# A change to a kernel

A Trainium2 kernel in Tile for eight cores. Each change is traced through the code before it is run; then its result is given, and at the end why.

## The inputs

From the reference program:

~~~python
D_MODEL = 1024
BATCH = 1
SEQ = 256
DEPTH = 2
DEC_BATCH = 1
DEC_SEQ = 512
PAST_LEN = 128
F32 = jnp.float32
NORM_EPS = 1e-6
HEAD_DIM = 64
ROT_DIM = HEAD_DIM // 4
ROPE_THETA = 500000.0
A_PATTERNS = ((128, 1), (512, 4), (2048, 16))
A_GROUPS = len(A_PATTERNS)
A_HEADS = 6
A_WIDTH = A_HEADS * HEAD_DIM
A_QKV = A_GROUPS * A_WIDTH
B_HEADS = 4
B_HEAD_DIM = 128
B_WIDTH = B_HEADS * B_HEAD_DIM
B_CONV = 3
B_CHUNK = 64
C_HEADS = 4
C_QK_DIM = HEAD_DIM
C_V_DIM = 2 * C_QK_DIM
C_QK_WIDTH = C_HEADS * 2 * C_QK_DIM
C_WIDTH = C_HEADS * C_V_DIM
C_QBLK = 128
N_BRANCH = 3
BRANCH_WIDTH = A_WIDTH + B_WIDTH + C_WIDTH
D_FF = -(-8 * D_MODEL // (3 * 256)) * 256
IN_SPLITS = (A_QKV, A_QKV, A_QKV, B_WIDTH, B_WIDTH, B_WIDTH, 4 * B_HEADS,
             C_QK_WIDTH, C_QK_WIDTH, C_WIDTH, N_BRANCH * D_MODEL)
IN_COLS = sum(IN_SPLITS)
IN_OFFSETS = tuple(int(v) for v in np.cumsum(IN_SPLITS)[:-1])
kernel_name = "hybrid_dilated_mlstm_diffattn_encoder"
def setup_float32(seed: int = 0) -> dict:
    key = jax.random.key(0)
    ks = jax.random.split(key, 24)
    def nrm(k, shape, scale):
        return jax.random.normal(k, shape, F32) * scale
    def gain(k, shape):
        return 1.0 + 0.05 * jax.random.normal(k, shape, F32)
    forget_mask = jnp.array([0.0, 1.0, 0.0, 1.0], F32)[None, :, None]
    forget_init = jnp.linspace(3.0, 6.0, B_HEADS, dtype=F32)[None, None, :]
    return {
        "x_prompt": nrm(ks[0], (BATCH, SEQ, D_MODEL), 1.0),
        "x_sample": nrm(ks[1], (DEC_BATCH, DEC_SEQ, D_MODEL), 1.0),
        "norm1_g": gain(ks[2], (DEPTH, D_MODEL)),
        "w_in": nrm(ks[3], (DEPTH, D_MODEL, IN_COLS), D_MODEL ** -0.5),
        "a_qn_g": gain(ks[4], (DEPTH, HEAD_DIM)),
        "a_kn_g": gain(ks[5], (DEPTH, HEAD_DIM)),
        "b_conv_w": nrm(ks[6], (DEPTH, B_CONV, B_WIDTH), B_CONV ** -0.5),
        "b_conv_b": nrm(ks[7], (DEPTH, B_WIDTH), 0.02),
        "b_wq": nrm(ks[8], (DEPTH, B_HEADS, B_HEAD_DIM, B_HEAD_DIM), B_HEAD_DIM ** -0.5),
        "b_wk": nrm(ks[9], (DEPTH, B_HEADS, B_HEAD_DIM, B_HEAD_DIM), B_HEAD_DIM ** -0.5),
        "b_gate_bias": nrm(ks[10], (DEPTH, 4, B_HEADS), 0.1) + forget_mask * forget_init,
        "b_hn_g": gain(ks[11], (DEPTH, B_WIDTH)),
        "c_qn_g": gain(ks[12], (DEPTH, C_QK_DIM)),
        "c_kn_g": gain(ks[13], (DEPTH, C_QK_DIM)),
        "c_lambda": nrm(ks[14], (DEPTH, 4, C_QK_DIM), 0.1),
        "c_hn_g": gain(ks[15], (DEPTH, C_V_DIM)),
        "w_branch": nrm(ks[16], (DEPTH, BRANCH_WIDTH, D_MODEL), B_WIDTH ** -0.5),
        "w_out": nrm(ks[17], (DEPTH, D_MODEL, D_MODEL), D_MODEL ** -0.5),
        "norm2_g": gain(ks[18], (DEPTH, D_MODEL)),
        "w_ffn_in": nrm(ks[19], (DEPTH, D_MODEL, 2 * D_FF), D_MODEL ** -0.5),
        "w_ffn_out": nrm(ks[20], (DEPTH, D_FF, D_MODEL), D_FF ** -0.5),
    }
def setup_float32(seed=0):
    import zlib
    import numpy as np
    out = dict(_drawn_inputs(seed))
    spreads = {}
    factors = {'a_qn_g': 8.0, 'a_kn_g': 8.0}
    for name, (base, spread) in spreads.items():
        noise = np.random.default_rng([zlib.crc32(name.encode()), seed]).standard_normal(out[name].shape)
        drawn = base * np.exp(spread * noise) if base else spread * noise
        out[name] = jnp.asarray(drawn.astype(out[name].dtype))
    for name, factor in factors.items():
        out[name] = (out[name] * factor).astype(out[name].dtype)
    return out
def setup_inputs():
    return {k: jnp.asarray(v).astype(jnp.bfloat16) for k, v in setup_float32(0).items()}
~~~

## The kernel

This version passes the check below. Parts that the changes do not touch are left out, as marked.

~~~python
import math
import ml_dtypes
import numpy as np
import concourse.bass as bass
from concourse import mybir
BF = mybir.dt.bfloat16
HF = mybir.dt.float16
F32 = mybir.dt.float32
AF = mybir.ActivationFunctionType
ALU = mybir.AluOpType
AX = mybir.AxisListType
EPS = 1e-6
NEG = -1e30
DEPTH = 2
SEC_T1, SEC_T2, SEC_T3, SEC_CQ, SEC_CK, SEC_BC, SEC_BO, SEC_VN, SEC_VC = 0, 128, 256, 384, 512, 640, 768, 896, 1232
NW = 1360
CLAMP = 1e18
def input_shard_spec():
    return {}
def _consts():
    c = {}
    i = np.arange(128)
# ... lines 23 to 50 left out
    C = np.ones((64, 768))
    S = np.zeros((64, 768))
# ... lines 53 to 56 left out
    C = np.concatenate([C, C], 0)
    S = np.concatenate([S, S], 0)
# ... lines 59 to 72 left out
    ch = np.concatenate([c[n] for n in half], 1).astype(np.float16)
# ... lines 74 to 77 left out
    for th in range(2):
        for dr in range(2):
# ... lines 80 to 85 left out
            for sb in range(2):
# ... lines 87 to 89 left out
                ct[th, :, o2 + 1024 + sb * 128 : o2 + 1024 + sb * 128 + 128] = np.where(ok, 0, NEG)
    return cb, ch, offs, cf, ct.astype(ml_dtypes.bfloat16)
def kernel(tc, ins, outs):
    nc = tc.nc
# ... lines 94 to 103 left out
    with ExitStack() as es:
# ... lines 105 to 107 left out
        sp = es.enter_context(tc.sbuf_pool(name="sp", bufs=1))
        wk = es.enter_context(tc.sbuf_pool(name="wk", bufs=2))
        bw = es.enter_context(tc.sbuf_pool(name="bw", bufs=7))
        f2 = es.enter_context(tc.sbuf_pool(name="f2", bufs=6))
        f3 = es.enter_context(tc.sbuf_pool(name="f3", bufs=3))
        t5 = es.enter_context(tc.sbuf_pool(name="t5", bufs=2))
# ... lines 114 to 118 left out
        def PR():
            return pr.tile([128, 512], F32, name="prt")
        def PN():
            return pn.tile([128, 512], F32, name="pnt")
        def PA():
            return pa.tile([128, 512], F32, name="pat")
        def PV():
            return pv_.tile([128, 512], F32, name="pvt")
        CH = ((0, 512), (512, 768))
        cb = sp.tile([128, cb_np.shape[1]], BF, name="cb")
        ch = sp.tile([128, ch_np.shape[1]], HF, name="ch")
        cf = sp.tile([128, 512], F32, name="cf")
        ct = sp.tile([128, 2560], BF, name="ct")
        def K(n):
            o, w = coff[n]
            return (ch if n in ("I", "BLK", "ROT", "CT", "ST") else cb)[:, o : o + w]
        identf, trif, trib, onef = cf[:, 0:128], cf[:, 128:256], cf[:, 256:384], cf[:, 384:512]
        xT = sp.tile([128, 2, 8, 48], F32, name="xT")
        XG = sp.tile([128, 8, 768], HF, name="XG")
        XN = sp.tile([128, 8, 768], HF, name="XN")
        XGf = XG[:].rearrange("p r f -> p (r f)")
        xa = XG.bitcast(BF)[:].rearrange("p r f -> p (r f)").rearrange("p (t c) -> p t c", t=6)
        nc.sync.dma_start(out=ch[:, 0:384], in_=ch_d[:, 0:384])
        for t in (0, 1, 4, 5, 2, 3):
            src = ins["x_sample"][0, t * 128 : t * 128 + 128, :] if t < 4 else ins["x_prompt"][0, (t - 4) * 128 : (t - 3) * 128, :]
            (nc.scalar if t % 2 == 0 else nc.sync).dma_start(out=xa[:, t, :], in_=src)
        rows = sp.tile([32, 128], BF, name="rows")
        rows2 = sp.tile([22, 128], BF, name="rows2")
# ... lines 147 to 149 left out
        for i, a in enumerate(("a_qn_g", "a_kn_g", None, "c_qn_g", "c_kn_g")):
# ... lines 151 to 153 left out
            else:
                q.dma_start(out=rows2[2 * i : 2 * i + 2, :].rearrange("l (r c) -> l r c", r=2), in_=ins[a][:, :].unsqueeze(1).to_broadcast([2, 2, 64]))
        q.dma_start(out=rows2[10:16, :], in_=ins["b_conv_w"][:, :, :].rearrange("l j c -> (l j) c")[:, bass.ds(hh * 128, 128)])
        q.dma_start(out=rows2[16:18, :], in_=ins["b_conv_b"][:, bass.ds(hh * 128, 128)])
        q.dma_start(out=rows2[18:20, :], in_=ins["b_hn_g"][:, bass.ds(hh * 128, 128)])
        q.dma_start(out=rows2[20:22, :], in_=ins["c_hn_g"][:, :])
        grow = sp.tile([128, 2, 16], BF, name="grow")
        lamr = sp.tile([128, 2, 256], BF, name="lamr")
        q.dma_start(out=grow[:].rearrange("p l f -> p (l f)"), in_=ins["b_gate_bias"][:, :, :].rearrange("l a b -> (l a b)").unsqueeze(0).to_broadcast([128, 32]))
        q.dma_start(out=cb[:], in_=cb_d[:, :])
        q.dma_start(out=cf[:], in_=cf_d[:, :])
        q.dma_start(out=lamr[:].rearrange("p l f -> p (l f)"), in_=ins["c_lambda"][:, :, :].rearrange("l a b -> (l a b)").unsqueeze(0).to_broadcast([128, 512]))
        q.dma_start(out=ct[:], in_=ct_d[bass.ds(th, 1), :, :].rearrange("a p f -> (a p) f"))
        prm = sp.tile([128, 56], F32, name="prm")
        ps = PA()
        psb = ps.bitcast(BF)
        ibf = sp.tile([54, 54], BF, name="ibf")
# ... lines 171 to 173 left out
        def n1g(l):
            return prm[:, l * 8 : l * 8 + 8]
        def n2g(l):
            return prm[:, 16 + l * 8 : 24 + l * 8]
        def gcol(l, i):
            return prm[:, 32 + 2 * i + l : 33 + 2 * i + l]
        def bcf(l, i):
            o = (42 + 3 * l + i) if i < 3 else {3: 48, 4: 50, 5: 52, 6: 54}[i] + l
            return prm[:, o : o + 1]
        epsc = sp.tile([128, 4], F32, name="epsc")
        nc.vector.memset(epsc[:, 0:1], EPS)
        nc.vector.memset(epsc[:, 1:2], -math.log(8.0))
        nc.vector.memset(epsc[0:64, 2:3], -math.log(8.0))
        nc.vector.memset(epsc[64:128, 2:3], 0.0)
        nc.vector.memset(epsc[:, 3:4], 0.0)
        eps = epsc[:, 0:1]
        lam = sp.tile([128, 2], F32, name="lam")
        chg = sp.tile([128, 2], F32, name="chg")
        nc.scalar.preload_act_table_set("natural_log_exp_and_others")
        wi = wp.tile([128, 8, NW], BF, name="wi")
        wbq = wp.tile([128, 2, 128], BF, name="wbq")
        rg = es.enter_context(tc.sbuf_pool(name="rg", bufs=7))
        def chunk():
            return rg.tile([128, 4096], BF, name="ring")
        def load_in(l):
            W = ins["w_in"][l].rearrange("(k p) c -> p k c", p=128)
            def ld(dst, off, n, base):
                nc.sync.dma_start(out=wi[:, :, dst : dst + n], in_=W[:, :, bass.ds(base + off, n)])
            def small():
                nc.sync.dma_start(out=wbq[:, 0, :], in_=ins["b_wq"][l, bass.ds(hh, 1), :, :].rearrange("a d e -> (a d) e"))
                nc.sync.dma_start(out=wbq[:, 1, :], in_=ins["b_wk"][l, bass.ds(hh, 1), :, :].rearrange("a d e -> (a d) e"))
# ... lines 205 to 209 left out
            if l == 0:
                small()
                nc.sync.dma_start(out=ch[:, 384:1920], in_=ch_d[:, 384:1920])
            ld(SEC_T1, ah * 64, 64, 0)
            ld(SEC_T1 + 64, ah * 64, 64, 384)
# ... lines 215 to 226 left out
        def load_gate(l, hold=None):
            W = ins["w_in"][l].rearrange("(k p) c -> p k c", p=128)
            for j in range(6):
                t = chunk()
                v = t[:].rearrange("p (k c) -> p k c", k=8)
                d = nc.sync.dma_start(out=v, in_=W[:, :, 6544 + j * 512 : 6544 + j * 512 + 512])
                if hold is not None:
                    tc.add_manual_dep(d.ins, hold, mybir.DependencyInfo(mybir.DependencyClass.Sync, mybir.DependencyReason.DATA), reason="hold")
                wts["g", j] = v
        def load_branch(l):
            Wb = ins["w_branch"][l]
            V = Wb[0:384, :].rearrange("(k p) c -> p k c", p=128)
# ... lines 239 to 243 left out
            V = Wb[384:1408, :].rearrange("(k p) c -> p k c", p=128)
# ... lines 245 to 250 left out
        def load_out(l):
            V = ins["w_out"][l].rearrange("(k p) c -> p k c", p=128)
            for j in range(2):
                t = chunk()
                v = t[:].rearrange("p (k c) -> p k c", c=1024)
                nc.sync.dma_start(out=v, in_=V[:, 4 * j : 4 * j + 4, :])
                for h in range(4):
                    wts["o", j * 4 + h] = v[:, h, :]
        def load_ffn(l):
            V = ins["w_ffn_in"][l].rearrange("(k p) c -> p k c", p=128)
# ... lines 261 to 265 left out
            U = ins["w_ffn_out"][l]
# ... lines 267 to 269 left out
            nc.sync.dma_start(out=v[0:96, 2, :], in_=U[bass.ds(pid * 352 + 256, 96), :])
            wts["f2"] = v
        GROUP = [list(range(8))]
        def bcast(out_ap, in_ap, **kw):
            with tc.collective(replica_groups=GROUP, shared_outs=[out_ap], sems=1) as cc:
                (recv,) = cc.sems
                inc = cc.remote_dma_broadcast_einops(out_ap, in_ap, remote_sem=recv, **kw)
                cc.wait_inc(recv, inc, acquire=[out_ap])
        xnT = sp.tile([128, 2, 8, 48], HF, name="xnT")
        xTk = xT[:].rearrange("p h k c -> p k h c")
        XNf = XN[:].rearrange("p k f -> p (k f)")
        pTb = sp.tile([128, 8, 192], BF, name="pTb")
        SO = sp.tile([128, 8, 192], HF, name="SO")
        nc.gpsimd.memset(SO[:], 0.0)
        V0 = sp.tile([128, 6, 128], HF, name="V0")
        V12 = sp.tile([128, 6, 2, 128], HF, name="V12")
        VBC = sp.tile([128, 6, 2, 130], HF, name="VBC")
# ... lines 287 to 289 left out
        cpad = sp.tile([128, 772], HF, name="cpad")
        nc.gpsimd.memset(cpad[:], 0.0)
        nMa = sp.tile([128, 768], BF, name="nMa")
        nMb = sp.tile([128, 768], BF, name="nMb")
        nc.gpsimd.memset(nMa[:], 0.0)
        nc.gpsimd.memset(nMb[:], 0.0)
        q0z = sp.tile([128, 768], HF, name="q0z")
        q1z = sp.tile([128, 768], HF, name="q1z")
        q2z = sp.tile([128, 768], HF, name="q2z")
        k2z = sp.tile([128, 768], HF, name="k2z")
        qCz = sp.tile([128, 2, 384], HF, name="qCz")
# ... lines 301 to 305 left out
        cumz = sp.tile([128, 2, 6], F32, name="cumz")
        nc.gpsimd.memset(cumz[:], 0.0)
        xb = f3.tile([128, 768], F32, name="f3k").bitcast(BF)[0:96, 0:1024]
        def rms_T(gt, h):
            xg = f3.tile([128, 768], F32, name="f3k")[:, 0:384].rearrange("p (k t) -> p k t", k=8)
            ps = PA()
            sq = bw.tile([128, 512], HF, name="bfw").bitcast(BF)[:, 0:384].rearrange("p (k t) -> p k t", k=8)
            nc.scalar.activation(sq, xT[:, h, :, :], AF.Square)
            nc.gpsimd.tensor_tensor(xg, xT[:, h, :, :], gt.unsqueeze(2).to_broadcast([128, 8, 48]), op=ALU.mult)
            for k in range(8):
                lo = nc.tensor.matmul(ps[:, 0:48], K("ONE"), sq[:, k, :], start=(k == 0), stop=(k == 7))
            r = f2.tile([128, 512], F32, name="f2k")[:, 0:48]
            nc.scalar.activation(r, ps[:, 0:48], AF.Ln, scale=1.0 / 1024, bias=eps)
            nc.scalar.activation(r, r, AF.Exp, scale=-0.5)
            for k0 in range(0, 8, 4) if h == 0 else (0,):
                k1 = k0 + 4 if h == 0 else 8
                nc.vector.tensor_tensor(xnT[:, h, k0:k1, :], xg[:, k0:k1, :], r.unsqueeze(1).to_broadcast([128, k1 - k0, 48]), op=ALU.mult)
            return lo
        def keep_warm(n, after, PP=None, src=None):
            if n == 0:
                return after
            with tc.issue_after(after.ins):
                ps = (PP or PV)()
                for _ in range(n):
                    mm_ = nc.tensor.matmul(ps[:, 0 : 512 if src is None else 384], K("IB") if src is None else K("I"), cb[:, 0:512] if src is None else src[:, 0:384], start=True, stop=True)
            return mm_
        def xgh(h):
            return XGf[:, h * 3072 : h * 3072 + 3072].rearrange("p (r f) -> p r f", r=8)
        def ag(h):
            bcast(xgh(h), xnT[:, h, :, :].rearrange("p k t -> p (k t)"), repeat="R p f -> S p R f")
        def sigmoid_from(dst, src, shape, neg_bias=None):
            e = f2.tile([128, 512], F32, name="f2k")
            ev = e[0 : shape[0], 0 : shape[1]]
            if neg_bias is None:
                nc.scalar.activation(ev, src, AF.Exp, scale=-1.0)
            else:
                nc.scalar.activation(ev, src, AF.Exp, scale=-1.0, bias=neg_bias)
            nc.vector.tensor_scalar(ev, ev, CLAMP, None, op0=ALU.min)
            nc.scalar.activation(ev, ev, AF.Ln, bias=1.0)
            return nc.scalar.activation(dst, ev, AF.Exp, scale=-1.0)
        def local_norm():
            g = n1g(0)
            st = wk.tile([128, 6], F32, name="stl")
            xns = {}
            order = (0, 1, 4, 5, 2, 3)
            for it, t in enumerate(order):
                junk = f2.tile([128, 512], F32, name="f2k").bitcast(BF)[:, :]
                if it % 3 != 2:
                    nc.scalar.activation(junk, xa[:, t, :], AF.Square, accum_out=st[:, t : t + 1])
                else:
                    nc.vector.scalar_tensor_tensor(junk, xa[:, t, :], 1.0, xa[:, t, :], op0=ALU.mult, op1=ALU.mult, accum_out=st[:, t : t + 1])
                if t in (1, 3, 5):
                    ss = st[:, t - 1 : t + 1]
                    nc.scalar.activation(ss, ss, AF.Ln, scale=1.0 / 1024, bias=eps)
                    nc.scalar.activation(ss, ss, AF.Exp, scale=-0.5)
                    for u_ in (t - 1, t):
                        xn = f2.tile([128, 512], F32, name="f2k").bitcast(HF)[:, :]
                        nc.vector.tensor_scalar(xn, xa[:, u_, :], st[:, u_ : u_ + 1], None, op0=ALU.mult)
                        xns[u_] = xn
                    if t == 3:
                        lastp = keep_warm(6, lastp, PA, ch)
                    for k4 in range(2):
                        ps = PR() if k4 == 0 else PN()
                        psb = ps.bitcast(HF)
                        for kk in range(4):
                            for j in range(2):
                                k = k4 * 4 + kk
                                lastp = nc.tensor.transpose(psb[:, kk * 256 + j * 128 : kk * 256 + j * 128 + 128], xns[t - 1 + j][:, k * 128 : k * 128 + 128], K("I"))
                        dst = XN[:, k4 * 4 : k4 * 4 + 4, (t - 1) * 128 : (t + 1) * 128]
                        if k4 == 1:
                            for kk in range(4):
                                last = nc.scalar.activation(dst[:, kk, :], psb[:, kk * 256 : kk * 256 + 256], AF.Copy, scale=g[:, 4 + kk : 5 + kk])
                            continue
                        lastv = nc.vector.tensor_tensor(dst, psb[:].rearrange("p (k t) -> p k t", k=4), g[:, k4 * 4 : k4 * 4 + 4].unsqueeze(2).to_broadcast([128, 4, 256]), op=ALU.mult)
            return last, lastv, lastp
        def own_xn():
            for t in range(2):
                nc.scalar.activation(xnT[:, t, :, 0:16], XN[:, :, bass.ds(pid * 16 + (512 + t * 128), 16)], AF.Copy)
                nc.scalar.activation(xnT[:, t, :, 16:48], XN[:, :, bass.ds(pid * 32 + t * 256, 32)], AF.Copy)
        for l in range(DEPTH):
            sig = w1.tile([128, 24, 96], HF, name="sig")
            def gates(js, PP):
                for j in js:
                    ps = PP()
                    for mm in range(4):
                        for k in range(8):
                            nc.tensor.matmul(ps[:, mm * 96 : mm * 96 + 96], wts["g", j][:, k, mm * 128 : mm * 128 + 128], xnT[:, :, k, :], start=(k == 0), stop=(k == 7))
                    sigmoid_from(sig[:, j * 4 : j * 4 + 4, :].rearrange("p k t -> p (k t)"), ps[:, 0:384], (128, 384))
# ... lines 394 to 407 left out
            else:
                for h in range(2):
                    Xh = xgh(h).rearrange("p r (k c) -> p k r c", k=8)
                    for kk in range(0, 8, 4):
                        nc.vector.tensor_copy(XN[:, kk : kk + 4, h * 256 : h * 256 + 256].rearrange("p k (r c) -> p k r c", r=8), Xh[:, kk : kk + 4, :, 16:48])
                    nc.scalar.activation(XN[:, :, 512 + h * 128 : 640 + h * 128].rearrange("p k (r c) -> p k r c", r=8), Xh[:, :, :, 0:16], AF.Copy)
            def proj(sec, h):
                ps = PR()
                for k in range(8):
                    nc.tensor.matmul(ps[:, 0:256], wi[:, k, sec : sec + 128], XN[:, k, h * 256 : h * 256 + 256], start=(k == 0), stop=(k == 7))
                for k in range(8):
                    nc.tensor.matmul(ps[:, 256:384], wi[:, k, sec : sec + 128], XN[:, k, 512 + h * 128 : 640 + h * 128], start=(k == 0), stop=(k == 7))
                return ps
            def pieces(h):
                return ((0, 256, h * 256), (256, 384, 512 + h * 128))
            def proj_half(sec):
                ps = PR()
                for k in range(8):
                    nc.tensor.matmul(ps[:, 0:256], wi[:, k, sec : sec + 128], XN[:, k, bass.ds(th * 256, 256)], start=(k == 0), stop=(k == 7))
                for k in range(8):
                    mmi = nc.tensor.matmul(ps[:, 256:384], wi[:, k, sec : sec + 128], XN[:, k, bass.ds(512 + th * 128, 128)], start=(k == 0), stop=(k == 7))
                return [(ps, 0, 384, mmi)]
            def qk_norm(ps, gi, ebias, C, S, pcs, dsts):
                n = 384
                sq = bw.tile([128, 512], HF, name="bfw").bitcast(BF)
                raw = bw.tile([128, 512], HF, name="bfw")
                nc.scalar.activation(sq[:, 0:n], ps[:, 0:n], AF.Square, scale=1.0 / 16)
                if gi >= 2:
                    nc.scalar.activation(raw[:, 0:n], ps[:, 0:n], AF.Copy, scale=gcol(l, gi))
                else:
                    nc.vector.tensor_scalar(raw[:, 0:n], ps[:, 0:n], gcol(l, gi), None, op0=ALU.mult)
                sps = PN()
                nc.tensor.matmul(sps[:, 0:n], K("BLK"), sq[:, 0:n], start=True, stop=True)
                r = f2.tile([128, 512], F32, name="f2k")
                nc.scalar.activation(r[:, 0:n], sps[:, 0:n], AF.Ln, bias=eps)
                nc.scalar.activation(r[:, 0:n], r[:, 0:n], AF.Exp, scale=-0.5, bias=ebias)
                ta = bw.tile([128, 512], HF, name="bfw")
                tb = bw.tile([128, 512], HF, name="bfw")
# ... lines 446 to 453 left out
            CT_, ST_ = K("CT"), K("ST")
            k01 = w1.tile([128, 768], HF, name="k01")
            kC = w1.tile([128, 768], HF, name="kC")
            def qk(sec, gi, ebias, h, dsts):
                qk_norm(proj(sec, h), gi, ebias, CT_[:, h * 384 : h * 384 + 384], ST_[:, h * 384 : h * 384 + 384], pieces(h), dsts)
            def t1(h):
                qk(SEC_T1, 0, epsc[:, 1:2], h, [(q0z[0:64, :], 0, 64), (q1z[64:128, :], 64, 128)])
            def t2(h):
                qk(SEC_T2, 1, epsc[:, 3:4], h, [(k01[:], 0, 128)])
            def t3(h):
                qk(SEC_T3, 2, epsc[:, 2:3], h, [(q2z[64:128, :], 0, 64), (k2z[64:128, :], 64, 128)])
            def ck(h):
                qk(SEC_CK, 4, epsc[:, 3:4], h, [(kC[:], 0, 128)])
            def bc(h):
                ps = proj(SEC_BC, h)
                nc.vector.tensor_copy(cpad[:, 1 + h * 256 : 257 + h * 256], ps[:, 0:256])
                nc.vector.tensor_copy(cpad[:, 515 + h * 128 : 643 + h * 128], ps[:, 256:384])
            G = w1.tile([128, 6, 16], F32, name="G")
            def vnat(ts):
                for t in ts:
                    ps = PV()
                    for k in range(8):
                        lt = XN[:, k, t * 128 : t * 128 + 128]
                        nc.tensor.matmul(ps[:, 0:336], lt, wi[:, k, SEC_VN : SEC_VN + 336], start=(k == 0), stop=(k == 7))
                    nc.scalar.activation(V0[:, t, 0:64], ps[:, 0:64], AF.Copy)
                    nc.vector.tensor_copy(VBC[:, t, :, 0:128], ps[:, 64:320].rearrange("p (a b) -> p a b", a=2))
                    nc.vector.tensor_tensor(G[:, t, :], ps[:, 320:336], grow[:, l, :], op=ALU.add)
# ... lines 481 to 489 left out
            dg = w1.tile([128, 3, 128], HF, name="dg")
            for j in range(3):
                nc.vector.tensor_scalar(dg[:, j, :], K("I"), bcf(l, j), None, op0=ALU.mult)
            u = w1.tile([128, 768], HF, name="u")
            kB = w1.tile([128, 768], HF, name="kB")
            qB = w1.tile([128, 384], HF, name="qB")
            for a, b in CH:
# ... lines 497 to 501 left out
                su = bw.tile([128, 512], HF, name="bfw")
# ... lines 503 to 505 left out
                nc.tensor.matmul(ps[:, 0:n], wbq[:, 1, :], u[:, a:b], start=True, stop=True)
                nc.scalar.activation(kB[:, a:b], ps[:, 0:n], AF.Copy, scale=1.0 / math.sqrt(128.0))
            ps = PN()
            nc.tensor.matmul(ps[:, 0:256], wbq[:, 0, :], u[:, bass.ds(th * 256, 256)], start=True, stop=True)
            nc.tensor.matmul(ps[:, 256:384], wbq[:, 0, :], u[:, bass.ds(512 + th * 128, 128)], start=True, stop=True)
            nc.scalar.activation(qB[:], ps[:, 0:384], AF.Copy)
            vnat((2, 3, 5))
            gh = w1.tile([128, 6, 4], F32, name="gh")
            nc.vector.tensor_copy(gh[:].unsqueeze(3), G[:].rearrange("p t (j h) -> p t j h", j=4)[:, :, :, bass.ds(hh, 1)])
            fv = gh[:, :, 1:4:2]
            nab = w1.tile([128, 6, 2], F32, name="nab")
            nc.vector.scalar_tensor_tensor(nab[:], fv, -1.0, fv, op0=ALU.mult, op1=ALU.min)
            nc.scalar.activation(nab[:], nab[:], AF.Exp)
            nc.scalar.activation(nab[:], nab[:], AF.Ln, bias=1.0)
            lf = w1.tile([128, 2, 6], F32, name="lf")
            nc.vector.scalar_tensor_tensor(lf[:].rearrange("p d t -> p t d"), fv, 0.0, nab[:], op0=ALU.min, op1=ALU.subtract)
            cum = cumz
            for d, o, a, b in ((0, 1, None, 0), (0, 2, 1, 1), (0, 3, 2, 2), (0, 5, None, 4), (1, 2, None, 3), (1, 1, 2, 2), (1, 0, 1, 1), (1, 4, None, 5)):
                if a is None:
                    nc.vector.tensor_copy(cum[:, d, o : o + 1], lf[:, d, b : b + 1])
                else:
                    nc.vector.tensor_tensor(cum[:, d, o : o + 1], cum[:, d, a : a + 1], lf[:, d, b : b + 1], op=ALU.add)
            bps = PA()
            for d, tri in ((0, trif), (1, trib)):
                nc.tensor.matmul(bps[:, d * 6 : d * 6 + 6], tri, lf[:, d, :], start=True, stop=False)
                nc.tensor.matmul(bps[:, d * 6 : d * 6 + 6], onef, cum[:, d, :], start=False, stop=True)
            bb = w1.tile([128, 2, 6], F32, name="bb")
            nc.vector.tensor_copy(bb[:], bps[:, 0:12].rearrange("p (d t) -> p d t", d=2))
            aa = w1.tile([128, 2, 6], F32, name="aa")
            nc.vector.tensor_tensor(aa[:], gh[:, :, 0:4:2].rearrange("p t d -> p d t"), bb[:], op=ALU.subtract)
            Ms = []
            for d in range(2):
                M = f3.tile([128, 768], F32, name="f3k")
                for a, b in CH:
                    ps = PA()
                    for t in range(a // 128, b // 128):
                        nc.tensor.matmul(ps[:, t * 128 - a : t * 128 - a + 128], aa[:, d, t : t + 1].to_broadcast([128, 128]), identf, start=True, stop=True)
# ... lines 543 to 547 left out
            mo = w1.tile([128, 3, 2], F32, name="mo")
            for d in range(2):
                for j in range(3):
                    mj = Ms[d][:, bass.ds(th * 256 + j * 128, 128)] if j < 2 else Ms[d][:, bass.ds(th * 128 + 512, 128)]
                    junk = wk.tile([128, 128], F32, name="tmp")
                    nc.vector.scalar_tensor_tensor(junk[:], mj, 1.0, identf, op0=ALU.mult, op1=ALU.mult, accum_out=mo[:, j, d : d + 1])
            emh = w1.tile([128, 3, 2], F32, name="emh")
            bbv = bb[:].rearrange("p d t -> p t d")
            nc.vector.tensor_tensor(emh[:, 0:2, :], mo[:, 0:2, :], bbv[:, bass.ds(th * 2, 2), :], op=ALU.add)
            nc.vector.tensor_tensor(emh[:, 2:3, :], mo[:, 2:3, :], bbv[:, bass.ds(th + 4, 1), :], op=ALU.add)
            nc.vector.tensor_scalar(emh[:], emh[:], -88.0, None, op0=ALU.max)
            nc.scalar.activation(emh[:], emh[:], AF.Exp, scale=-1.0)
            t1(1)
            t2(1)
# ... lines 562 to 564 left out
            CQ_, SQ_ = CT_[:, bass.ds(th * 384, 384)], ST_[:, bass.ds(th * 384, 384)]
            qk_norm(ps, 3, epsc[:, 1:2], CQ_, SQ_, ((0, 384, 0),), [(qCz[0:64, 0, :], 0, 64), (qCz[64:128, 1, :], 64, 128)])
            D = XGf[:, 0:2560].rearrange("p (d f) -> p d f", d=2)
            for d in range(2):
                Xm = t5.tile([128, 1280], F32, name="t5k")
                o2 = d * 1280
                nc.gpsimd.tensor_tensor(
                    Xm[:, 0:1024].rearrange("p (s t) -> p s t", s=4),
                    ct[:, o2 : o2 + 1024].rearrange("p (s t) -> p s t", s=4),
                    Ms[d][:, bass.ds(th * 256, 256)].unsqueeze(1).to_broadcast([128, 4, 256]),
                    op=ALU.subtract,
                )
                nc.gpsimd.tensor_tensor(
                    Xm[:, 1024:1280].rearrange("p (s t) -> p s t", s=2),
                    ct[:, o2 + 1024 : o2 + 1280].rearrange("p (s t) -> p s t", s=2),
                    Ms[d][:, bass.ds(th * 128 + 512, 128)].unsqueeze(1).to_broadcast([128, 2, 128]),
                    op=ALU.subtract,
                )
                for s in range(6):
                    a, b = (s * 256, s * 256 + 256) if s < 4 else (1024 + (s - 4) * 128, 1024 + (s - 4) * 128 + 128)
                    nc.scalar.activation(D[:, d, a:b], Xm[:, a:b], AF.Exp, bias=aa[:, d, s : s + 1])
            for ts in (range(4), range(4, 6)):
                ps = PV()
# ... lines 588 to 591 left out
                n = len(ts)
                nc.scalar.activation(V12[:, ts[0] : ts[0] + n, :, 0:64], ps[:, 0 : n * 128].rearrange("p (t a b) -> p t a b", t=n, a=2), AF.Copy)
            ps, _, _, boi = proj_half(SEC_BO)[0]
            so = bw.tile([128, 512], HF, name="bfw")[:, 0:384]
            sga = sigmoid_from(so, ps[:, 0:384], (128, 384))
            sog = w1.tile([128, 384], HF, name="sog")
# ... lines 598 to 603 left out
            if l == 0:
                with tc.issue_after(sgi.ins), tc.issue_after(boi.ins), tc.issue_after(sga.ins):
                    for l_ in range(DEPTH):
                            li = 0.8 - 0.6 * math.exp(-0.3 * l_)
                            lpr = wk.tile([128, 2, 64], F32, name="lampr")
                            lv = lamr[:, l_, :].rearrange("p (a b c) -> p a b c", a=2, b=2)
                            nc.vector.tensor_tensor(lpr[:], lv[:, :, 0, :], lv[:, :, 1, :], op=ALU.mult)
                            ss = wk.tile([128, 2], F32, name="lamss")
                            nc.vector.reduce_sum(ss[:], lpr[:], axis=AX.X)
                            nc.scalar.activation(ss[:], ss[:], AF.Exp)
                            nc.vector.tensor_tensor(lam[:, l_ : l_ + 1], ss[:, 0:1], ss[:, 1:2], op=ALU.subtract)
                            nc.vector.tensor_scalar(lam[:, l_ : l_ + 1], lam[:, l_ : l_ + 1], li, None, op0=ALU.add)
                            nc.vector.tensor_scalar(chg[:, l_ : l_ + 1], bcf(l_, 5), 1.0 - li, None, op0=ALU.mult)
                    ps = PV()
                    psb = ps.bitcast(BF)
                    for k in range(8):
                        nc.tensor.transpose(psb[:, k * 96 : k * 96 + 96], xb[:, k * 128 : k * 128 + 128], K("IB")[0:96, 0:96])
                    nc.vector.tensor_copy(xTk, psb[:, 0:768].rearrange("p (k h c) -> p k h c", k=8, h=2))
            if l == 0:
                gates(range(0, 3), PR)
            def cls(tile_, t):
                if t < 4:
                    return tile_[:, t:512:4]
                return tile_[:, 512 + (t - 4) : 768 : 2]
            def nat(tile_, t):
                return tile_[:, t * 128 : t * 128 + 128]
            def window(t):
                lo, hi = (0, 512) if t < 4 else (512, 768)
                a, b = max(lo, t * 128 - 64), min(hi, t * 128 + 192)
                w0 = a - (t * 128 - 64)
                return a, b, w0
            mx = w1.tile([128, 12], BF, name="mx")
            for t in range(6):
                ps = PA()
                a, b, w0 = window(t)
                nc.tensor.matmul(ps[:, 0 : b - a], nat(q0z, t), k01[:, a:b], start=True, stop=False)
                nc.tensor.matmul(ps[:, 0 : b - a], K("IB"), K("MN")[:, w0 : w0 + b - a], start=False, stop=True)
                nc.vector.reduce_max(mx[:, t : t + 1], ps[:, 0 : b - a], axis=AX.X)
                ps = PA()
                nc.tensor.matmul(ps[:, 0:256], K("IB"), K("MS") if t < 4 else K("MP"), start=True, stop=False)
                nc.tensor.matmul(ps[:, 0:128], cls(q1z, t), cls(k01, t), start=False, stop=False)
                nc.tensor.matmul(ps[:, 128:256], cls(q2z, t), cls(k2z, t), start=False, stop=True)
                nc.vector.reduce_max(mx[:, 6 + t : 7 + t], ps[:, 0:256], axis=AX.X)
            ncl = bw.tile([128, 512], HF, name="bfw").bitcast(BF)[0:1, :]
            nM = nMa
            for s0, s1, r in ((0, 512, 4), (512, 768, 2)):
                psn = PA()
                psb = psn.bitcast(BF)
                n = s1 - s0
                for t in range(s0 // 128, s1 // 128):
                    o = t * 128 - s0
                    nc.tensor.transpose(psb[0:1, 512 + o : 512 + o + 128], mx[:, 6 + t : 7 + t], K("IB"))
                    nc.tensor.transpose(psb[0:1, o : o + 128], mx[:, t : t + 1], K("IB"))
                nc.scalar.activation(ncl[:, 0:n], psb[0:1, 512 : 512 + n], AF.Copy)
                nc.vector.tensor_tensor(
                    nM[0:1, s0:s1].rearrange("p (i r) -> p i r", r=r),
# ... lines 660 to 664 left out
            mc = w1.tile([128, 6], BF, name="mc")
# ... lines 666 to 675 left out
            for m in range(2):
                for t in range(3):
                    o = m * 384 + t * 128
                    nc.tensor.transpose(psb[0:1, o : o + 128], mc[:, m * 3 + t : m * 3 + t + 1], K("IB"))
            nc.scalar.activation(nMc[0:1, :], psb[0:1, 0:768], AF.Copy)
            gates(range(3, 6), PV)
            P = D
# ... lines 683 to 690 left out
            hn = w1.tile([128, 3, 128], F32, name="hn")
            hss = w1.tile([128, 3], F32, name="hss")
            dB = wk.tile([128, 3, 2], F32, name="dB")
            pvBb = [PR(), PR()]
            pvB = [(b_[:, 0:130], b_[:, 130:260]) for b_ in pvBb] + [(pvBb[0][:, 260:390], pvBb[1][:, 260:390])]
            for t in range(3):
                for d in range(2):
# ... lines 698 to 701 left out
            for j in range(2):
                nc.vector.tensor_copy(dB[:, j, :].unsqueeze(2), pvBb[j][:, 0:260].rearrange("p (d c) -> p d c", d=2)[:, :, 128:129])
                nc.vector.tensor_copy(dB[:, 2, j : j + 1], pvBb[j][:, 388:389])
            pvs = [PV(), PV()]
            first = {0: True, 1: True}
            work = [("c", t) for t in range(4)] + [("n", t) for t in range(4)] + [("c", 4), ("c", 5), ("n", 4), ("n", 5)]
            for kind, t in work:
                seq = 0 if t < 4 else 1
                lastw = (kind, t) in (("n", 3), ("n", 5))
                ps = PA()
                PT = wk.tile([128, 256], HF, name="PT")
                if kind == "n":
# ... lines 714 to 733 left out
            rd = f3.tile([128, 768], F32, name="f3k")[0:64, :]
            SOa = SO[0:64, :, 0:96].rearrange("p r (t c) -> p t r c", t=2)
            for seq, (a, b) in enumerate(CH):
                pv = pvs[seq]
                nc.scalar.activation(rd[:, a:b], pv[64:128, 0 : b - a], AF.Ln)
                nc.scalar.activation(rd[:, a:b], rd[:, a:b], AF.Exp, scale=-1.0)
                c0, c1 = (16, 48) if seq == 0 else (0, 16)
                nc.vector.tensor_tensor(
# ... lines 742 to 747 left out
            nc.vector.tensor_tensor(dB[:], dB[:], emh[:], op=ALU.max)
            nc.vector.reciprocal(dB[:], dB[:])
            for t in range(3):
                pv = pvB[t]
                tmp = wk.tile([128, 128], F32, name="tmp")
                nc.vector.tensor_scalar(tmp[:], pv[0][:, 0:128], dB[:, t, 0:1], None, op0=ALU.mult)
                nc.vector.scalar_tensor_tensor(hn[:, t, :], pv[1][:, 0:128], dB[:, t, 1:2], tmp[:], op0=ALU.mult, op1=ALU.add)
                nc.vector.scalar_tensor_tensor(tmp[:], hn[:, t, :], 1.0, hn[:, t, :], op0=ALU.mult, op1=ALU.mult, accum_out=hss[:, t : t + 1])
            nc.scalar.activation(hss[:], hss[:], AF.Ln, scale=1.0 / 128, bias=eps)
            nc.scalar.activation(hss[:], hss[:], AF.Exp, scale=-0.5)
            hb = bw.tile([128, 512], HF, name="bfw")[:, 0:384].rearrange("p (t c) -> p t c", t=3)
            ps = PA()
            psb = ps.bitcast(HF)
            for t in range(3):
# ... lines 762 to 765 left out
            PC = XGf[:, 2560:5120].rearrange("p (d f) -> p d f", d=2)
            for m in range(2):
                for c0, blks in ((0, (0, 1)), (512, (2, 3)), (1024, (4, 5))):
                    ps = PN()
                    w = 256 if blks[0] < 4 else 128
                    q0 = 0 if w == 256 else 256
                    for j, s in enumerate(blks):
                        nc.tensor.matmul(ps[:, j * w : j * w + w], kC[:, s * 128 : s * 128 + 128], qCz[:, m, q0 : q0 + w], start=True, stop=False)
                        nc.tensor.matmul(ps[:, j * w : j * w + w], ones1, nMc[:, m * 384 + q0 : m * 384 + q0 + w], start=False, stop=True)
                    nc.scalar.activation(PC[:, m, c0 : c0 + 2 * w], ps[:, 0 : 2 * w], AF.Exp)
            oc = w1.tile([128, 3, 128], F32, name="oc")
            oss = w1.tile([128, 3], F32, name="oss")
            dC = wk.tile([128, 3, 2], F32, name="dC")
            pvCb = [PN(), PN()]
            pvC = [(b_[:, 0:130], b_[:, 130:260]) for b_ in pvCb] + [(pvCb[0][:, 260:390], pvCb[1][:, 260:390])]
            for t in range(3):
                for d in range(2):
                    sb = range(4) if t < 2 else range(4, 6)
                    for s in sb:
                        a = s * 256 + t * 128 if s < 4 else 1024 + (s - 4) * 128
                        lastc = nc.tensor.matmul(pvC[t][d][:, 0:129], PC[:, d, a : a + 128], VBC[:, s, 1, 0:129], start=(s == sb[0]), stop=(s == sb[-1]))
            for j in range(2):
                nc.vector.reciprocal(dC[:, j, :].unsqueeze(2), pvCb[j][:, 0:260].rearrange("p (d c) -> p d c", d=2)[:, :, 128:129])
                nc.vector.reciprocal(dC[:, 2, j : j + 1], pvCb[j][:, 388:389])
            RO = XN[:, 0:2, :].rearrange("p a (r c) -> p (a r) c", c=192)
            with tc.collective(replica_groups=GROUP, shared_outs=[RO[:, :, 0:144]], sems=1) as cc:
                ia = cc.remote_dma_broadcast_einops(RO[:, :, 0:144], SO[:, :, 0:144], remote_sem=cc.sems[0], rearrange="R p S f -> S p R f")
                cc.wait_inc(cc.sems[0], ia, acquire=[RO[:, :, 0:144]])
            RA = w1.tile([128, 3, 96], HF, name="RA")
            nc.gpsimd.tensor_copy(RA[0:64, :, :], RO[0:64, 0:6:2, 0:96])
            nc.gpsimd.tensor_copy(RA[64:128, :, :], RO[0:64, 1:6:2, 0:96])
            wm = keep_warm(2, lastc)
            with tc.issue_after(wm.ins):
                mT = w1.tile([128, 8, 96], HF, name="mT")
                mixps = {}
                for br in (1, 0):
                    for half in range(2):
                        ps = PR() if br == 1 else PV()
                        for mm in range(4):
                            cs = slice((half * 4 + mm) * 128, (half * 4 + mm) * 128 + 128)
                            if br == 0:
                                ops = [(wts["a", a], RA[:, a, :]) for a in range(3)]
                            else:
                                ops = [(wts["b", (br - 1) * 4 + h], RO[:, 2 * h : 2 * h + 2, 48 + 48 * br : 96 + 48 * br]) for h in range(4)]
                            for j, (w, rh) in enumerate(ops):
                                mmx = nc.tensor.matmul(ps[:, mm * 96 : mm * 96 + 96], w[:, cs], rh, start=(j == 0), stop=(j == len(ops) - 1))
                        mixps[br, half] = ps
            with tc.issue_after(mmx.ins):
                nc.vector.tensor_scalar(dC[:, :, 1], dC[:, :, 1], lam[:, l : l + 1], None, op0=ALU.mult)
                for t in range(3):
                    pvc = pvC[t]
                    tmp = wk.tile([128, 128], F32, name="tmp")
                    nc.scalar.activation(tmp[:], pvc[1][:, 0:128], AF.Copy, scale=dC[:, t, 1:2])
                    nc.vector.scalar_tensor_tensor(oc[:, t, :], pvc[0][:, 0:128], dC[:, t, 0:1], tmp[:], op0=ALU.mult, op1=ALU.subtract)
                    nc.scalar.activation(tmp[:], oc[:, t, :], AF.Square, accum_out=oss[:, t : t + 1])
                nc.scalar.activation(oss[:], oss[:], AF.Ln, scale=1.0 / 128, bias=eps)
                nc.scalar.activation(oss[:], oss[:], AF.Exp, scale=-0.5)
                ob = bw.tile([128, 512], HF, name="bfw")[:, 0:384].rearrange("p (t c) -> p t c", t=3)
                ps = PA()
                psb = ps.bitcast(HF)
                for t in range(3):
                    nc.vector.tensor_scalar(ob[:, t, :], oc[:, t, :], oss[:, t : t + 1], None, op0=ALU.mult)
                    lastt = nc.tensor.transpose(psb[:, t * 128 : t * 128 + 128], ob[:, t, :], K("I"))
                nc.vector.tensor_scalar(SO[:, :, 160:192], psb[:, 0:256].rearrange("p (r c) -> p r c", r=8), chg[:, l : l + 1], None, op0=ALU.mult)
                lastso = nc.vector.tensor_scalar(SO[:, :, 144:160], psb[:, 256:384].rearrange("p (r c) -> p r c", r=8), chg[:, l : l + 1], None, op0=ALU.mult)
            with tc.collective(replica_groups=GROUP, shared_outs=[RO[:, :, 144:192]], sems=1) as cc:
                ic = cc.remote_dma_broadcast_einops(RO[:, :, 144:192], SO[:, :, 144:192], remote_sem=cc.sems[0], rearrange="R p S f -> S p R f")
                cc.wait_inc(cc.sems[0], ic, acquire=[RO[:, :, 144:192]])
            with tc.issue_after(lastso.ins):
                for br in (1, 0):
                    for half in range(2):
# ... lines 837 to 842 left out
                        else:
                            nc.vector.tensor_tensor(sv, pv4, sv, op=ALU.mult)
                            nc.gpsimd.tensor_tensor(mT[:, hs, :], mT[:, hs, :], sv, op=ALU.add)
            wm = keep_warm(6, lastt, PA)
            with tc.issue_after(wm.ins):
                for br in (2,):
                    for half in range(2):
# ... lines 850 to 863 left out
                        else:
                            nc.vector.tensor_tensor(sv, pv4, sv, op=ALU.mult)
                            nc.vector.tensor_tensor(mT[:, hs, :], mT[:, hs, :], sv, op=ALU.add)
            pso = [PR(), PA()]
            for kh in range(2):
                for half in range(2):
# ... lines 870 to 873 left out
                    if kh == 1:
                        hs = slice(half * 4, half * 4 + 4)
                        nc.vector.tensor_tensor(xTk[:, hs, :, :], pso[half][:, 0:384].rearrange("p (k h c) -> p k h c", k=4, h=2), xTk[:, hs, :, :], op=ALU.add)
            wm = keep_warm(5, lastw_)
            with tc.issue_after(wm.ins):
                for h in range(2):
                    lr = rms_T(n2g(l), h)
            wm = keep_warm(10, lr)
            def xk(h, k0, k1):
                return xgh(h)[:, :, k0 * 48 : k1 * 48]
            PCS = ((0, 0, 4), (0, 4, 8), (1, 0, 8))
# ... lines 885 to 891 left out
            hT = t5.tile([128, 3, 768], BF, name="t5k")
            hold = None
            last_layer = l == DEPTH - 1
            for h in range(2):
                for m in range(3):
                    n = 128 if m < 2 else 96
                    pgu = []
                    for gu in range(2):
                        ps = ((PR, PA), (PN, PV))[m % 2][gu]()
                        for k in range(8):
                            if hold is None:
# ... lines 903 to 908 left out
                    e = f2.tile([128, 512], F32, name="f2k")
                    ev = e[0:n, 0:384]
                    nc.scalar.activation(ev, pgu[0], AF.Exp, scale=-1.0)
                    nc.vector.tensor_scalar(ev, ev, CLAMP, None, op0=ALU.min)
                    nc.scalar.activation(ev, ev, AF.Ln, bias=1.0)
                    nc.scalar.activation(ev, ev, AF.Exp, scale=-1.0)
                    nc.vector.tensor_tensor(ev, pgu[0], ev, op=ALU.mult)
                    nc.vector.tensor_tensor(hT[0:n, m, h * 384 : h * 384 + 384], pgu[1], ev, op=ALU.mult)
# ... lines 917 to 920 left out
                if last_layer:
                    xoT = bw.tile([128, 512], HF, name="bfw").bitcast(BF)[:, 0:384].rearrange("p (k t) -> p k t", k=8)
                with tc.collective(replica_groups=GROUP, shared_outs=rT, sems=2) as cc:
                    incs = []
                    for q in range(2):
                        for cq_ in range(4):
                            ct_ = q * 4 + cq_
                            ps = (PR, PA, PN, PV)[ct_ % 4]()
                            for m in range(3):
                                n = 128 if m < 2 else 96
                                nc.tensor.matmul(ps[:, 0:384], wts["f2"][0:n, m, ct_ * 128 : ct_ * 128 + 128], hT[0:n, m, h * 384 : h * 384 + 384], start=(m == 0), stop=(m == 2))
# ... lines 932 to 938 left out
                    for q in range(2):
                        cc.wait_inc(cc.sems[q], incs[q], acquire=[rT[q]])
                        if h == 0:
                            ps = f2.tile([128, 512], F32, name="f2k")
# ... lines 943 to 953 left out
                else:
                    fins = [chunk()[0:48, :].rearrange("p (r c) -> p r c", c=512) for _ in range(2)]
                    with tc.collective(replica_groups=GROUP, shared_outs=fins, sems=2) as cc:
                        incs = []
                        for q in range(2):
# ... lines 959 to 962 left out
                            xo = f2.tile([128, 512], F32, name="f2k").bitcast(BF)[0:48, 0:512]
# ... lines 964 to 975 left out
~~~

## The check

Each version is built for the chip and then run in the instruction-level simulator with its race detector on. The run must end, and the outputs must be finite and agree with the reference within bounds. A version can fail by a data race, a semaphore race, a deadlock, NaN or inf, wrong values, a read of memory that it has not written, or a refusal by the build. The simulator fills memory that was never written with NaN and refuses most reads of bytes that still belong to an earlier tile. Tile gives a tile its slot at its first write; tiles of one tag take their slots in the order in which the code first writes them, while other ready work may be reordered; a deadlock over slots is found when the kernel is built. The race detector takes semaphore waits and drains, with what follows from them, as order. Queue order serves between TensorE's matmuls and transposes, except in the row-tile case below; on another engine it does not order a compute instruction's write after an earlier compute instruction's read, whatever the distance. It also counts as data races, when nothing orders them, two engines on one PSUM bank and 32-partition quadrant, reads included; two matmuls from different row tiles of one tiling mode into one bank and quadrant; and two Pool instructions in which different Q7 cores both read or both write the same 16 partitions, the cores being counted from each operand's start partition. A wait on an engine's compute instruction covers its earlier compute instructions. Most reads of SBUF or PSUM bytes last written under another tensor's name are refused, padding included.

## Change 1, to the kernel above

~~~diff
--- before.py
+++ after.py
@@ -188,6 +188,7 @@
         nc.vector.memset(epsc[:, 3:4], 0.0)
         eps = epsc[:, 0:1]
         lam = sp.tile([128, 2], F32, name="lam")
+        lamn = sp.tile([128, 2], F32, name="lamn")
         chg = sp.tile([128, 2], F32, name="chg")
         nc.scalar.preload_act_table_set("natural_log_exp_and_others")
         wi = wp.tile([128, 8, NW], BF, name="wi")
@@ -363,7 +364,7 @@
                         nc.vector.tensor_scalar(xn, xa[:, u_, :], st[:, u_ : u_ + 1], None, op0=ALU.mult)
                         xns[u_] = xn
                     if t == 3:
-                        lastp = keep_warm(6, lastp, PA, ch)
+                        lastp = keep_warm(8, lastp, PA, ch)
                     for k4 in range(2):
                         ps = PR() if k4 == 0 else PN()
                         psb = ps.bitcast(HF)
@@ -613,6 +614,7 @@
                             nc.scalar.activation(ss[:], ss[:], AF.Exp)
                             nc.vector.tensor_tensor(lam[:, l_ : l_ + 1], ss[:, 0:1], ss[:, 1:2], op=ALU.subtract)
                             nc.vector.tensor_scalar(lam[:, l_ : l_ + 1], lam[:, l_ : l_ + 1], li, None, op0=ALU.add)
+                            nc.vector.tensor_scalar(lamn[:, l_ : l_ + 1], lam[:, l_ : l_ + 1], -1.0, None, op0=ALU.mult)
                             nc.vector.tensor_scalar(chg[:, l_ : l_ + 1], bcf(l_, 5), 1.0 - li, None, op0=ALU.mult)
                     ps = PV()
                     psb = ps.bitcast(BF)
@@ -777,16 +779,19 @@
             oss = w1.tile([128, 3], F32, name="oss")
             dC = wk.tile([128, 3, 2], F32, name="dC")
             pvCb = [PN(), PN()]
-            pvC = [(b_[:, 0:130], b_[:, 130:260]) for b_ in pvCb] + [(pvCb[0][:, 260:390], pvCb[1][:, 260:390])]
-            for t in range(3):
-                for d in range(2):
+            pvC = [tuple(b_[:, t * 129 : t * 129 + 129] for b_ in pvCb) for t in range(3)]
+            for d in range(2):
+                for t in range(3):
                     sb = range(4) if t < 2 else range(4, 6)
                     for s in sb:
                         a = s * 256 + t * 128 if s < 4 else 1024 + (s - 4) * 128
                         lastc = nc.tensor.matmul(pvC[t][d][:, 0:129], PC[:, d, a : a + 128], VBC[:, s, 1, 0:129], start=(s == sb[0]), stop=(s == sb[-1]))
-            for j in range(2):
-                nc.vector.reciprocal(dC[:, j, :].unsqueeze(2), pvCb[j][:, 0:260].rearrange("p (d c) -> p d c", d=2)[:, :, 128:129])
-                nc.vector.reciprocal(dC[:, 2, j : j + 1], pvCb[j][:, 388:389])
+            nd = [b_[:, 0:387].rearrange("p (t c) -> p t c", t=3)[:, :, 128] for b_ in pvCb]
+            n0s = f2.tile([128, 512], F32, name="f2k")
+            nc.scalar.activation(n0s[:, 0:387], pvCb[0][:, 0:387], AF.Copy)
+            n0v = n0s[:, 0:387].rearrange("p (t c) -> p t c", t=3)
+            nc.vector.reciprocal(dC[:, :, 1], nd[1])
+            nc.vector.scalar_tensor_tensor(dC[:, :, 1], n0v[:, :, 128], lamn[:, l : l + 1], dC[:, :, 1], op0=ALU.mult, op1=ALU.mult)
             RO = XN[:, 0:2, :].rearrange("p a (r c) -> p (a r) c", c=192)
             with tc.collective(replica_groups=GROUP, shared_outs=[RO[:, :, 0:144]], sems=1) as cc:
                 ia = cc.remote_dma_broadcast_einops(RO[:, :, 0:144], SO[:, :, 0:144], remote_sem=cc.sems[0], rearrange="R p S f -> S p R f")
@@ -811,14 +816,14 @@
                                 mmx = nc.tensor.matmul(ps[:, mm * 96 : mm * 96 + 96], w[:, cs], rh, start=(j == 0), stop=(j == len(ops) - 1))
                         mixps[br, half] = ps
             with tc.issue_after(mmx.ins):
-                nc.vector.tensor_scalar(dC[:, :, 1], dC[:, :, 1], lam[:, l : l + 1], None, op0=ALU.mult)
+                sqs = f2.tile([128, 512], F32, name="f2k")
                 for t in range(3):
                     pvc = pvC[t]
-                    tmp = wk.tile([128, 128], F32, name="tmp")
-                    nc.scalar.activation(tmp[:], pvc[1][:, 0:128], AF.Copy, scale=dC[:, t, 1:2])
-                    nc.vector.scalar_tensor_tensor(oc[:, t, :], pvc[0][:, 0:128], dC[:, t, 0:1], tmp[:], op0=ALU.mult, op1=ALU.subtract)
-                    nc.scalar.activation(tmp[:], oc[:, t, :], AF.Square, accum_out=oss[:, t : t + 1])
-                nc.scalar.activation(oss[:], oss[:], AF.Ln, scale=1.0 / 128, bias=eps)
+                    nc.vector.scalar_tensor_tensor(oc[:, t, :], pvc[1][:, 0:128], dC[:, t, 1:2], n0v[:, t, 0:128], op0=ALU.mult, op1=ALU.add)
+                    nc.scalar.activation(sqs[:, t * 128 : t * 128 + 128], oc[:, t, :], AF.Square, accum_out=oss[:, t : t + 1])
+                nc.vector.scalar_tensor_tensor(dC[:, :, 0], n0v[:, :, 128], 128.0 * EPS, n0v[:, :, 128], op0=ALU.mult, op1=ALU.mult)
+                nc.vector.tensor_tensor(oss[:], oss[:], dC[:, :, 0], op=ALU.add)
+                nc.scalar.activation(oss[:], oss[:], AF.Ln, scale=1.0 / 128)
                 nc.scalar.activation(oss[:], oss[:], AF.Exp, scale=-0.5)
                 ob = bw.tile([128, 512], HF, name="bfw")[:, 0:384].rearrange("p (t c) -> p t c", t=3)
                 ps = PA()
~~~

### Trace

**Step 1. The hunks.**
- Hunk 1 adds `lamn`, a [128, 2] F32 tile in `sp` (8 bytes a partition before padding).
- Hunk 2 raises the count in `keep_warm(6, lastp, PA, ch)` to 8, on one PA bank.
- Hunk 3 adds one VectorE write per `l_` of `lamn` from `lam`.
- Hunk 4 repacks `pvC` at a pitch of 129 columns with `d` = bank, swaps the loops, copies bank 0 to `n0s` (tag `f2k`), and fills `dC[:, :, 1]` with a new product.
- Hunk 5 adds `sqs` (tag `f2k`), drops `tmp` and the old `lam` scaling, forms `oc` unnormalised, and folds epsilon into `oss` through `dC[:, :, 0]`.

**Step 2. `keep_warm` with 8.** Each trip writes `ps[:, 0:384]` with start and stop set, reading `K("I")` and `ch[:, 0:384]`. The same `ps` is used by all eight. These are TensorE writes of one full-array tile shape, for which queue order serves. The result is never read, and `lastp` is still the last matmul. Nothing new is read, so this closes.

**Step 3. Who writes `lamn` before its read?** The block under `if l == 0:` loops over `l_` in 0 and 1, and writes `lamn[:, 0:1]` and `lamn[:, 1:2]` from `lam`, just after `lam` receives `li`. The reader is `lamn[:, l : l + 1]` in hunk 4, which comes later in the code at l = 0 and again at l = 1. Both columns are written under that name, and Tile waits on the dependency. The new op sits inside three `issue_after` blocks, which point to earlier instructions only, so no cycle arises.

**Step 4. PSUM layout.** Columns are t = 0: 0 to 129, t = 1: 129 to 258, t = 2: 258 to 387. The end is 387 × 4 = 1548 bytes, inside 2048. Does an odd start column break a rule? 129 × 4 = 516 is a multiple of 4, and the Trainium skill page on SBUF asks for a multiple of the element size. The 8-byte PSUM cacheline is described as a matter of speed.

**Step 5. Accumulation in one bank.** Does a later `start` damage an earlier group? First trips: d = 0, t = 0, s = 0..3 into bank 0 columns 0:129, with start at s = 0 and stop at s = 3. Then t = 1, s = 0 starts at column 129. Middle: t = 2, s = 4, 5 into 258:387. Last: d = 1, t = 2, s = 5 into bank 1. A start clears bits over the whole bank, but by the Trainium skill page on PSUM it leaves the data. Each group ends before the next begins in that bank, so no later matmul needs a cleared bit. `a` stays right: for t = 2, s = 5 it is 1024 + 128 = 1152, ending at 1280. Every one of the 387 columns is written.

**Step 6. Bank collisions.** ACT reads bank 0 by `nc.scalar.activation(n0s[:, 0:387], pvCb[0][:, 0:387], AF.Copy)` while TensorE may write bank 1. The two `PN()` tiles lie in different banks, so this is allowed. VectorE reads `nd[1]`, after the last matmul there. Later only VectorE reads `pvCb[1]`. Bank 0 has no reader after the copy, so its earlier release cannot strand anyone. The first writes still go `pvCb[0]`, then `pvCb[1]`.

**Step 7. Views and operand rules.** `pvCb[j][:, 0:387]` splits into t = 3 and c = 129, and index 128 gives [128, 3] with step 129. `dC[:, :, 1]` is [128, 3] with step 2. `reciprocal` has one PSUM input. The next op has `n0v` and `dC` in SBUF, both from partition 0, with output exactly over its second input, element for element. For `oc`, in0 is `pvc[1]` in PSUM and in1 is `n0v` in SBUF, so only one tensor comes from PSUM. `dC[:, t, 1:2]` is a [128, 1] F32 scalar. All of these are legal.

**Step 8. Slots of `f2k`.** `f2` has 6 buffers. `n0s` is first written before the collective and is held until the `dC[:, :, 0]` op. In between, the printed code first-writes only `sqs`, so two slots are live. The earlier tiles end with readers placed earlier. The `r` tiles of `rms_T` come later and wait on instructions before them. Is there a cycle through `issue_after(mmx.ins)`? `mmx` needs `RA`, `RO` and PR/PV banks, none of which depends on `n0s` being released. No deadlock follows.

**Step 9. Written bytes.** `n0v` covers 0:387 of `n0s`, all written. `dC[:, :, 0]` is no longer written by a reciprocal. Is it read first? The code writes it in the `128.0 * EPS` op, then `tensor_tensor(oss[:], oss[:], dC[:, :, 0])` reads it. `sqs` has three disjoint 128-column writes and no reader. Each `oss` column comes from `accum_out` at t = 0, 1, 2 before the add.

**Step 10. Arithmetic.** Let N0, N1 be the denominators. `dC[:, :, 1]` = N0 · (−lam) · (1/N1). Then `oc` = P1 · that + P0 = N0 · (P0/N0 − lam · P1/N1), which is N0 times the old value. The sum of squares is N0² times the old sum. Adding 128 · EPS · N0² and scaling by 1/128 gives N0² · (mean + EPS), whose inverse root times `oc` restores the old result, with N0 > 0. The sign matches the removed `subtract`.

**Step 11. Range.** Can N0² leave F32? `PC` is fp16, so each entry is at most 65504 and N0 is at most 512 times that, about 3.4e7. The square is about 1e15. On the low side, an fp16 subnormal of 6e-8 squared times 1.28e-4 is near 5e-19, still normal. The old reciprocal needed N0 nonzero as well. `Ln` without a bias has the form already used for `rd`.

**Step 12. Removed lines.** The `tmp` tiles in that loop go, together with their waits. ACT now writes `sqs`, which nothing else touches, and squares `oc[:, t, :]` after VectorE writes it. `oc` is then read by `ob` as before. The left-out lines 837 to 842 and 850 to 863 are not judged.

**Step 13. Weighing.** No step ends in a fault. The riskiest new access is the packed bank with three starts. It is closed by the loop order `for d` / `for t` / `for s`, which finishes each group before the next start. Next is the long-lived `n0s`, covered by `bufs=6`. The forecast is that the version runs to the end with values equal up to rounding.

Verdict before the run: it passes the check (chance of passing: 90 in 100).

### Result

The version passed the check.

## Why change 1 passed

A near version read memory that it had not written, or went out of bounds:

~~~text
concourse.bass_interp.WorkerFailure: Worker process crashed during simulation: 1 (exit code 1), 2 (exit code 1), 3 (exit code 1), 4 (exit code 1), 5 (exit code 1), 6 (exit code 1), 7 (exit code 1), 8 (exit code 1)
Worker 1 raised RuntimeError: Attempt to read data for psum tensor pnt_1627 (id: 112) accessed memory that's potentially conflicting with
- pnt_1612 (line 122, id: 110)
(The other workers' errors are in this exception's `raised`, and on stderr.)
~~~

From that version to this one:

~~~diff
--- before.py
+++ after.py
@@ -780,5 +780,5 @@
             dC = wk.tile([128, 3, 2], F32, name="dC")
             pvCb = [PN(), PN()]
-            pvC = [tuple(b_[:, t * 130 : t * 130 + 130] for b_ in pvCb) for t in range(3)]
+            pvC = [tuple(b_[:, t * 129 : t * 129 + 129] for b_ in pvCb) for t in range(3)]
             for d in range(2):
                 for t in range(3):
@@ -787,8 +787,8 @@
                         a = s * 256 + t * 128 if s < 4 else 1024 + (s - 4) * 128
                         lastc = nc.tensor.matmul(pvC[t][d][:, 0:129], PC[:, d, a : a + 128], VBC[:, s, 1, 0:129], start=(s == sb[0]), stop=(s == sb[-1]))
-            nd = [b_[:, 0:390].rearrange("p (t c) -> p t c", t=3)[:, :, 128] for b_ in pvCb]
+            nd = [b_[:, 0:387].rearrange("p (t c) -> p t c", t=3)[:, :, 128] for b_ in pvCb]
             n0s = f2.tile([128, 512], F32, name="f2k")
-            nc.scalar.activation(n0s[:, 0:390], pvCb[0][:, 0:390], AF.Copy)
-            n0v = n0s[:, 0:390].rearrange("p (t c) -> p t c", t=3)
+            nc.scalar.activation(n0s[:, 0:387], pvCb[0][:, 0:387], AF.Copy)
+            n0v = n0s[:, 0:387].rearrange("p (t c) -> p t c", t=3)
             nc.vector.reciprocal(dC[:, :, 1], nd[1])
             nc.vector.scalar_tensor_tensor(dC[:, :, 1], n0v[:, :, 128], lamn[:, l : l + 1], dC[:, :, 1], op0=ALU.mult, op1=ALU.mult)
~~~

The version holds because the new wide copy reads only columns that the matmuls wrote. `nc.scalar.activation(n0s[:, 0:387], pvCb[0][:, 0:387], AF.Copy)` is the only printed read of `pvCb` that takes a whole span. Each matmul writes `pvC[t][d][:, 0:129]`. At pitch 129 the three groups fill 0:129, 129:258 and 258:387, so all 387 columns belong to this tile.

The near version had pitch 130 and copied 0:390. Its matmuls still wrote 129 columns, so columns 129, 259 and 389 were left unwritten under the new tile's name. The message names `pnt_1627` as the tensor read and `pnt_1612` as the earlier holder of conflicting bytes, both of the tag that `PN()` uses. The message does not print the instruction; of the printed reads of `pvCb` only the copy covers columns 129, 259 and 389, as the others take column 128 or columns 0:128 of a group, and the version that differs only in the pitch and the copied span passes.

The deciding rule is the check's: most reads of SBUF or PSUM bytes last written under another tensor's name are refused, padding included.

The kernel before the change also used pitch 130 but read only `[:, :, 128:129]`, `388:389` and `[:, 0:128]`, which kept the gaps out of every read.

In the near version no printed line uses the three gap values after the copy, so the refusal shows no wrong result on a chip (not run).

The trace in hindsight. The deciding facts are in step 5, "Every one of the 387 columns is written", and step 9, "0:387 of `n0s`, all written": 3 × 129 = 387. Step 13 ranked the three starts in one bank as the riskiest access, while the near version's run shows the padding of the copied span to be the fragile point. Step 11's bound, 512 × 65504 or about 3.4e7, takes column 128 of `VBC` as ones, whose fill is left out; step 10's N0 > 0 rests on it too. The result supports the values of steps 10 and 11 for the test's inputs, and settles the slot question of step 8 for the build. It settles nothing about the chip.

To carry over. When narrow reads of a PSUM tile are replaced by one wide copy, compare the copied columns with the columns the matmuls write, since a pitch wider than the output leaves gaps that still belong to the bank's earlier tile.
